# Slot budget of the mixing output projection: which split activation pairs are kept, and where the others are made

A Trainium2 kernel in Tile, reviewed for correctness before it was run.

## The reference

~~~python
import jax, jax.numpy as jnp
from jax import lax
import numpy as np
D_MODEL = 2048
BATCH = 1
SEQ = 256
DEPTH = 1
RET_HEADS = 8
RET_QK_DIM = 128
RET_V_DIM = 256
RET_CHUNK = 128
RET_ROPE_BASE = 10000.0
SWA_Q_HEADS = 32
SWA_KV_HEADS = 8
SWA_HEAD_DIM = 64
SWA_WINDOW = 128
SWA_BLOCK = 128
D_FF = 5632
NORM_EPS = 1e-6
NEG_INF = -1e30
RET_QK_W = RET_HEADS * RET_QK_DIM
RET_V_W = RET_HEADS * RET_V_DIM
SWA_Q_W = SWA_Q_HEADS * SWA_HEAD_DIM
SWA_KV_W = SWA_KV_HEADS * SWA_HEAD_DIM
IN_SIZES = [RET_QK_W, RET_QK_W, RET_V_W, RET_V_W, SWA_Q_W, SWA_KV_W, SWA_KV_W, D_MODEL, D_MODEL]
IN_WIDTH = sum(IN_SIZES)
IN_SPLITS = [int(v) for v in np.cumsum(IN_SIZES)[:-1]]
N_MOD = 9
kernel_name = 'hybrid_retention_swa_macaron_adaln'
def rms_norm(x, gain):
    xf = x.astype(jnp.float32)
    y = xf * lax.rsqrt(jnp.mean(xf * xf, axis=-1, keepdims=True) + NORM_EPS)
    return (y * gain.astype(jnp.float32)).astype(x.dtype)
def modulate(h, shift, scale):
    return h * (1.0 + scale[:, None, :]) + shift[:, None, :]
def swiglu(h, w_gu, w_down):
    gate, up = jnp.split(h @ w_gu, 2, axis=-1)
    return (jax.nn.silu(gate) * up) @ w_down
def rotary(t, pos):
    half = t.shape[-1] // 2
    inv_freq = 1.0 / (RET_ROPE_BASE ** (jnp.arange(half, dtype=jnp.float32) / half))
    ang = pos[:, None] * inv_freq[None, :]
    cos = jnp.cos(ang)[None, :, None, :]
    sin = jnp.sin(ang)[None, :, None, :]
    t1, t2 = t[..., :half], t[..., half:]
    return jnp.concatenate([t1 * cos - t2 * sin, t2 * cos + t1 * sin], axis=-1)
def retention_chunkwise(q, k, v):
    b, s, h, dk = q.shape
    dv = v.shape[-1]
    C = RET_CHUNK
    n = s // C
    log_gamma = jnp.log(1.0 - 2.0 ** (-5.0 - jnp.arange(h, dtype=jnp.float32)))
    idx = jnp.arange(C, dtype=jnp.float32)
    diff = idx[:, None] - idx[None, :]
    intra_decay = jnp.where(diff[None] >= 0,
                            jnp.exp(log_gamma[:, None, None] * jnp.maximum(diff, 0.0)[None]), 0.0)
    k = k * (dk ** -0.5)
    qc = q.reshape(b, n, C, h, dk)
    kc = k.reshape(b, n, C, h, dk)
    vc = v.reshape(b, n, C, h, dv)
    scores = jnp.einsum('bnqhd,bnkhd->bnhqk', qc, kc) * intra_decay[None, None]
    intra = jnp.einsum('bnhqk,bnkhe->bnqhe', scores, vc)
    k_decay = jnp.exp(log_gamma[None, :] * (C - 1.0 - idx[:, None]))
    chunk_kv = jnp.einsum('bnkhd,kh,bnkhe->nbhde', kc, k_decay, vc)
    chunk_decay = jnp.exp(log_gamma * C)[None, :, None, None]
    def step(state, kv):
        return chunk_decay * state + kv, state
    _, prev = lax.scan(step, jnp.zeros((b, h, dk, dv), jnp.float32), chunk_kv)
    q_decay = jnp.exp(log_gamma[None, :] * (idx[:, None] + 1.0))
    cross = jnp.einsum('bnqhd,nbhde->bnqhe', qc, prev) * q_decay[None, None, :, :, None]
    return (intra + cross).reshape(b, s, h, dv)
def swa_with_sinks(q, k, v, sinks):
    b, s, hq, d = q.shape
    hkv = k.shape[2]
    g = hq // hkv
    L = SWA_BLOCK
    n = s // L
    qb = q.reshape(b, n, L, hkv, g, d)
    def band(t):
        tp = jnp.pad(t, ((0, 0), (L, 0), (0, 0), (0, 0)))
        prev = tp[:, :s].reshape(b, n, L, hkv, d)
        cur = t.reshape(b, n, L, hkv, d)
        return jnp.concatenate([prev, cur], axis=2)
    kb, vb = band(k), band(v)
    logits = jnp.einsum('bnqhgd,bnkhd->bnhgqk', qb, kb).astype(jnp.float32) * (d ** -0.5)
    iq = jnp.arange(L)[:, None]
    ik = jnp.arange(2 * L)[None, :]
    rel = iq + L - ik
    blk = jnp.arange(n)[:, None, None]
    valid = (rel >= 0)[None] & (rel < SWA_WINDOW)[None] & (blk * L - L + ik[None] >= 0)
    logits = jnp.where(valid[None, :, None, None], logits, NEG_INF)
    sink = jnp.broadcast_to(sinks.reshape(hkv, g).astype(jnp.float32)[None, None, :, :, None, None],
                            logits.shape[:-1] + (1,))
    probs = jax.nn.softmax(jnp.concatenate([logits, sink], axis=-1), axis=-1)[..., :-1]
    out = jnp.einsum('bnhgqk,bnkhd->bnqhgd', probs.astype(v.dtype), vb)
    return out.reshape(b, s, hq * d)
def token_mixing(h, w_in, w_ret_branch, w_swa_branch, w_out, sinks):
    b, s, _ = h.shape
    rq, rk, rv, rg, sq, sk, sv, gl_ret, gl_swa = jnp.split(h @ w_in, IN_SPLITS, axis=-1)
    pos = jnp.arange(s, dtype=jnp.float32)
    rq = rotary(rq.reshape(b, s, RET_HEADS, RET_QK_DIM).astype(jnp.float32), pos)
    rk = rotary(rk.reshape(b, s, RET_HEADS, RET_QK_DIM).astype(jnp.float32), pos)
    rv = rv.reshape(b, s, RET_HEADS, RET_V_DIM).astype(jnp.float32)
    ro = retention_chunkwise(rq, rk, rv)
    ro = ro * lax.rsqrt(jnp.mean(ro * ro, axis=-1, keepdims=True) + NORM_EPS)
    ro = (jax.nn.silu(rg.astype(jnp.float32)) * ro.reshape(b, s, RET_V_W)).astype(h.dtype)
    y_ret = ro @ w_ret_branch
    so = swa_with_sinks(sq.reshape(b, s, SWA_Q_HEADS, SWA_HEAD_DIM),
                        sk.reshape(b, s, SWA_KV_HEADS, SWA_HEAD_DIM),
                        sv.reshape(b, s, SWA_KV_HEADS, SWA_HEAD_DIM), sinks)
    y_swa = so @ w_swa_branch
    merged = jax.nn.sigmoid(gl_ret) * y_ret + jax.nn.sigmoid(gl_swa) * y_swa
    return merged @ w_out
def setup_inputs(seed: int = 0) -> dict:
    key = jax.random.key(seed)
    ks = jax.random.split(key, 18)
    f32 = jnp.float32
    D = D_MODEL
    def nrm(k, shape, scale):
        return jax.random.normal(k, shape, f32) * scale
    return {
        'x': nrm(ks[0], (BATCH, SEQ, D), 1.0),
        'c': nrm(ks[1], (BATCH, D), 1.0),
        'w_ada': nrm(ks[2], (DEPTH, D, N_MOD * D), 0.5 * D ** -0.5),
        'b_ada': nrm(ks[3], (DEPTH, N_MOD * D), 0.01),
        'norm_ffn1': 1.0 + nrm(ks[4], (DEPTH, D), 0.02),
        'w_ffn1_gu': nrm(ks[5], (DEPTH, D, 2 * D_FF), D ** -0.5),
        'w_ffn1_down': nrm(ks[6], (DEPTH, D_FF, D), D_FF ** -0.5),
        'norm_mix': 1.0 + nrm(ks[7], (DEPTH, D), 0.02),
        'w_in': nrm(ks[8], (DEPTH, D, IN_WIDTH), D ** -0.5),
        'w_ret_branch': nrm(ks[9], (DEPTH, RET_V_W, D), RET_V_W ** -0.5),
        'w_swa_branch': nrm(ks[10], (DEPTH, SWA_Q_W, D), SWA_Q_W ** -0.5),
        'w_out': nrm(ks[11], (DEPTH, D, D), D ** -0.5),
        'sinks': nrm(ks[12], (DEPTH, SWA_Q_HEADS), 1.0),
        'norm_ffn2': 1.0 + nrm(ks[13], (DEPTH, D), 0.02),
        'w_ffn2_gu': nrm(ks[14], (DEPTH, D, 2 * D_FF), D ** -0.5),
        'w_ffn2_down': nrm(ks[15], (DEPTH, D_FF, D), D_FF ** -0.5),
        'norm_final': 1.0 + nrm(ks[16], (D,), 0.02),
    }
def reference(x, c, w_ada, b_ada, norm_ffn1, w_ffn1_gu, w_ffn1_down, norm_mix, w_in,
              w_ret_branch, w_swa_branch, w_out, sinks, norm_ffn2, w_ffn2_gu, w_ffn2_down,
              norm_final):
    b = x.shape[0]
    c_act = jax.nn.silu(c)
    for l in range(DEPTH):
        mod = (c_act @ w_ada[l] + b_ada[l]).reshape(b, N_MOD, D_MODEL)
        h = modulate(rms_norm(x, norm_ffn1[l]), mod[:, 0], mod[:, 1])
        x = x + 0.5 * mod[:, 2][:, None, :] * swiglu(h, w_ffn1_gu[l], w_ffn1_down[l])
        h = modulate(rms_norm(x, norm_mix[l]), mod[:, 3], mod[:, 4])
        x = x + mod[:, 5][:, None, :] * token_mixing(h, w_in[l], w_ret_branch[l], w_swa_branch[l],
                                                      w_out[l], sinks[l])
        h = modulate(rms_norm(x, norm_ffn2[l]), mod[:, 6], mod[:, 7])
        x = x + 0.5 * mod[:, 8][:, None, :] * swiglu(h, w_ffn2_gu[l], w_ffn2_down[l])
    return rms_norm(x, norm_final)
_drawn_inputs = setup_inputs
def setup_inputs(seed=0):
    import zlib
    import numpy as np
    out = dict(_drawn_inputs(seed))
    spreads = {}
    factors = {'b_ada': 6.85,
     'norm_ffn1': 8.0,
     'norm_mix': 8.0,
     'sinks': 64.0,
     'norm_ffn2': 21.86,
     'norm_final': 8.57}
    for name, (base, spread) in spreads.items():
        noise = np.random.default_rng([zlib.crc32(name.encode()), seed]).standard_normal(out[name].shape)
        drawn = base * np.exp(spread * noise) if base else spread * noise
        out[name] = __import__('jax').numpy.asarray(drawn.astype(out[name].dtype))
    for name, factor in factors.items():
        out[name] = (out[name] * factor).astype(out[name].dtype)
    return out
~~~

## The kernel before

This version deadlocked:

~~~text
DeadlockException: Deadlock detected!
Tile gf_16191 (needed by I-16193, InstDMACopy from kernel.py::1322) is waiting for a slot of tag 'hh' of pool 'one' (bufs=1); all of that tag's slots are held by hh_2105_12115.
Tile home_2196_12658 (needed by I-12661, InstTensorCopy from kernel.py::380) is waiting for a slot of tag 'slot' of pool 'slots' (bufs=4); all of that tag's slots are held by home_2103_12113, home_2104_12114, home_2177_12518, home_2184_12559.
Tile raw_2214_12695 (needed by I-12696, InstDMACopy from kernel.py::278) is waiting for a slot of tag 'raw' of pool 'raws' (bufs=4); all of that tag's slots are held by raw_2197_12659, raw_2211_12689, raw_2212_12691, raw_2213_12693.
If the tiles on a line above must be live at the same time, raise bufs= for their tag or give some of them another tag.
  line 1425, in kernel: with _tile.TileContext(nc, schedule_with_timeline_sim=True) as tc:
~~~

Parts that the change does not touch are left out, as marked.

~~~python
from contextlib import ExitStack
import numpy as np
import concourse.bass as bass
import concourse.tile as tile
from concourse import mybir
from concourse._compat import with_exitstack
F32 = mybir.dt.float32
F32R = mybir.dt.float32r
U16 = mybir.dt.uint16
AF = mybir.ActivationFunctionType
ALU = mybir.AluOpType
AX = mybir.AxisListType
PSUM = bass.MemoryType.PSUM
P = 128
S = 256
D = 2048
DFF = 5632
NT = S // P
KD = D // P
KF = DFF // P
CH = 512
KB = 4
EPS = 1e-6
RAWS = 4
EARLY = 8
RH, RDK, RDV = 8, 128, 256
QH, KVH, HD = 32, 8, 64
O_RQ, O_RK, O_RV, O_RG = 0, 1024, 2048, 4096
O_SQ, O_SK, O_SV, O_GR, O_GS = 6144, 8192, 8704, 9216, 11264
C_ID = 0
C_COS = C_ID + P
C_SIN = C_COS + NT * 64
C_MASK = C_SIN + NT * 64
C_DEC = C_MASK + 3 * P
C_END = C_DEC + RH * 2 * P
# ... lines 36 to 89 left out
):
# ... lines 91 to 93 left out
    one = ctx.enter_context(tc.tile_pool(name="one", bufs=1))
    raws = ctx.enter_context(tc.tile_pool(name="raws", bufs=RAWS))
    wsp = ctx.enter_context(tc.tile_pool(name="wsp", bufs=3))
    asp = ctx.enter_context(tc.tile_pool(name="asp", bufs=2))
    slots = ctx.enter_context(tc.tile_pool(name="slots", bufs=4))
    tmp = ctx.enter_context(tc.tile_pool(name="tmp", bufs=5))
    flat = ctx.enter_context(tc.tile_pool(name="flat", bufs=3))
    back = ctx.enter_context(tc.tile_pool(name="back", bufs=4))
    two = ctx.enter_context(tc.tile_pool(name="two", bufs=2))
    psa = ctx.enter_context(tc.tile_pool(name="psa", bufs=4, space=PSUM))
    psm = ctx.enter_context(tc.tile_pool(name="psm", bufs=2, space=PSUM))
    psd = ctx.enter_context(tc.tile_pool(name="psd", bufs=2, space=PSUM))
    HALF = -0.5
# ... lines 107 to 110 left out
    def acc_bank():
        return psa.tile([P, CH], F32, tag="acc", name=nm("pa"))
    def bank():
        return psm.tile([P, CH], F32, tag="ps", name=nm("ps"))
    def side_bank():
        return psd.tile([P, CH], F32, tag="pd", name=nm("pd"))
    def t512():
        return tmp.tile([P, CH], F32, tag="t512", name=nm("t"))
    def a512():
        return t512()
    def slot():
        return slots.tile([P, KD * S], F32, tag="slot", name=nm("slot"))
    def small(n, tag):
        return two.tile([P, n], F32, tag=tag, name=nm(tag))
    small_c = one.tile([P, C_DEC], F32, tag="small_c", name="small_c")
    ident = small_c[:, C_ID : C_ID + P]
    c_row = one.tile([P, D], F32, tag="row", name="c_row")[0:1, :]
# ... lines 128 to 139 left out
    x_sb = one.tile([P, NT, D], F32, tag="x", name="x_sb")
    eps = one.tile([P, 1], F32, tag="eps", name="eps")
# ... lines 142 to 144 left out
    sink_b = one.tile([P, QH], F32, tag="sink", name="sink_b")
    cact = one.tile([P, D], F32, tag="cact", name="cact")
# ... lines 147 to 150 left out
    gains = one.tile([P, 3, KD], F32, tag="gains", name="gains")
    bcols = one.tile([P, 9, KD], F32, tag="bcols", name="bcols")
# ... lines 153 to 171 left out
    modc = one.tile([P, 9, KD], F32, tag="modc", name="modc")
    AQ = 4
# ... lines 174 to 190 left out
    def ada_sums():
        return two.tile([P, KD, AQ], F32, tag="sums", name=nm("sums"))
# ... lines 193 to 203 left out
    def raw_row():
        raw = raws.tile([P, KB, CH], F32, tag="raw", name=nm("raw"))
        return raw.rearrange("p k n -> p (k n)")
    def two_rows(both=None):
        both = slot() if both is None else both
        turn = [both[:, :D], both[:, D:]]
        def place():
            turn.append(turn.pop(0))
            return turn[-1]
        return place
    def conditioning(outputs, place, behind):
        tiles = [(m, k) for m, _, _ in outputs for k in range(KD)]
        held = {}
        step = 0
        for m, gain, row in outputs:
            sums = ada_sums()
            for k in range(KD):
                for q in range(AQ):
                    for i in range(step // AQ, min((step + pace["ahead"]) // AQ + 1, len(tiles))):
                        if i not in held:
                            held[i] = place()
                            ada_load(*tiles[i], held[i])
                    if behind is not None and step < 2 * AQ:
                        with tc.issue_after(behind.ins):
                            ada_pass(k, held[step // AQ], sums, q)
                    else:
                        ada_pass(k, held[step // AQ], sums, q)
                    step += 1
                    if k == KD - 1 and q == AQ - 1:
                        ada_end(m, slice(0, KD), sums, gain)
                        if row is not None:
# ... lines 235 to 240 left out
        nc.scalar.mul(flat, ps[:KD, :P], row)
        nc.gpsimd.dma_start(gate_d[m // 3].rearrange("(k p) -> k p", p=P), flat)
    def gate_row():
        return one.tile([P, D], F32, tag="row", name=nm("row"))
    gate_d = [tc.dram_tile([D], F32, name=f"gate_d{i}") for i in range(3)]
    def gate_load(row, m):
        return nc.gpsimd.dma_start(row, gate_d[m // 3][None, :].broadcast_to([P, D]))
    pace = {"steps": iter(()), "rate": 0.0, "due": 0.0, "behind": None}
    def set_pace(outputs, halves, place, ahead):
        assert next(pace["steps"], None) is None
        pace["steps"] = conditioning(outputs, place, pace["behind"])
        pace["rate"] = len(outputs) * KD * AQ / halves
        pace["due"] = 0.0
        pace["ahead"] = ahead
    def tick():
        pace["due"] += pace["rate"]
        while pace["due"] >= 1.0:
            pace["due"] -= 1.0
            next(pace["steps"], None)
    turns = []
    def turn_step():
        for one_turn in list(turns):
            if next(one_turn, turns) is turns:
                turns.remove(one_turn)
    def soon(one_turn):
        next(one_turn)
        turns.append(one_turn)
    side = []
    def step():
        while side:
            try:
                next(side[0])
                break
            except StopIteration:
                side.pop(0)
    def load(w, kb, c0):
        raw = raws.tile([P, KB, CH], F32, tag="raw", name=nm("raw"))
        nc.sync.dma_start(raw, w[c0 // CH, :, kb * KB : (kb + 1) * KB, :])
        return raw
    def products(banks, ah, al, wh, wl, starts, ends, halves=range(NT)):
        n = ah.shape[1]
        for j in range(n):
            first, last = starts and j == 0, ends and j == n - 1
            for t in halves:
                ts = slice(t * P, (t + 1) * P)
                ps = banks[t]
                nc.tensor.matmul(ps, ah[:, j, ts], wh[:, j, :], start=first, stop=False)
                nc.tensor.matmul(ps, al[:, j, ts], wh[:, j, :], start=False, stop=False)
                newest.append(
                    nc.tensor.matmul(
                        ps, ah[:, j, ts], wl[:, j, :], start=False, stop=last
                    ).ins
                )
                del newest[:-1]
    def split(pool, tag, src, n, hi_engine="act"):
        k = src.shape[1]
        hi = pool.tile([P, 2, n], F32R, tag=tag + "h", name=nm(tag + "h"))[:, :k, :]
        lo = pool.tile([P, 2, n], F32R, tag=tag + "l", name=nm(tag + "l"))[:, :k, :]
        cast.append(nc.scalar.copy(hi, src).ins)
        del cast[:-1]
        low.append(nc.vector.tensor_sub(lo, src, hi.bitcast(F32)).ins)
        del low[:-1]
        return hi, lo
    cast, low, newest = [], [], []
    def pair_tile():
        return asp.tile([P, 2, CH], F32, tag="a", name=nm("a"))
    class Held:
        def __init__(self):
            self.hi = one.tile([P, KD, S], F32R, tag="hh", name=nm("hh"))
            self.lo = one.tile([P, KD, S], F32R, tag="hl", name=nm("hl"))
        def pair(self, k2):
            return self.hi[:, 2 * k2 : 2 * k2 + 2, :], self.lo[:, 2 * k2 : 2 * k2 + 2, :]
    class Whole:
        def __init__(self, tiles):
            self.tiles = tiles
        def pair(self, k2, home=None):
            t = self.tiles[k2 * 2 // KD]
            j = (2 * k2) % KD
            v = t.rearrange("p (k s) -> p k s", s=S)[:, j : j + 2, :]
            if home is None:
                both = pair_tile()
                home = [both[:, i].bitcast(F32R) for i in range(2)]
            hi, lo = (one_half.rearrange("p (k s) -> p k s", k=2) for one_half in home)
            nc.scalar.copy(hi, v)
            nc.vector.tensor_sub(lo, v, hi.bitcast(F32))
            return hi, lo
    class Kept(Whole):
        def __init__(self, tiles, homes):
            super().__init__(tiles)
            self.homes = [
                one_home.rearrange("p i (h n) -> p (i h) n", h=2) for one_home in homes
            ]
            self.made = {}
        def pair(self, k2, home=None):
            if k2 not in self.made:
                both = self.homes[k2 // 4][:, k2 % 4, :].rearrange("p (i n) -> p i n", i=2)
                self.made[k2] = super().pair(k2, [both[:, i] for i in range(2)])
            return self.made[k2]
    def gemm_part(act, w, col0s, banks, kb, KT, ahead=None):
        pairs = [act.pair(kb * 2 + h) for h in range(2)]
        for i, c0 in enumerate(col0s):
            raw = None if ahead else load(w, kb, c0)
            for h in range(2):
                if ahead:
                    wh, wl = ahead[h]
                else:
                    wh, wl = split(wsp, "w", raw[:, 2 * h : 2 * h + 2, :], CH)
                ah, al = pairs[h]
                products(
                    banks[i], ah, al, wh, wl, kb + h == 0, kb * KB + 2 * h + 2 == KT
                )
                tick()
            turn_step()
    def gemm(act, w, col0s, KT=KD, ahead=None):
        banks = [[acc_bank() for _ in range(NT)] for _ in col0s]
        for kb in range(KT // KB):
            gemm_part(act, w, col0s, banks, kb, KT, None if kb else ahead)
            step()
        return banks
    def home_tile():
        return slots.tile([P, 2, KD * P], F32R, tag="slot", name=nm("home"))
    def views_of(home):
        return [home[:, i].rearrange("p (k n) -> p k n", n=CH) for i in range(2)]
    def home_views():
        return views_of(home_tile())
    def at_first_use(make):
        made = []
        def get():
            if not made:
                made.append(make())
            return made[0]
        return get
    def weight(w, kb, c0, home=None):
        raw = load(w, kb, c0)
        def part(h):
            src = raw[:, 2 * h : 2 * h + 2, :]
            if home is None:
                return split(wsp, "w", src, CH)
            hi, lo = (home[i][:, 2 * h : 2 * h + 2, :] for i in range(2))
            nc.scalar.copy(hi, src)
            nc.vector.tensor_sub(lo, src, hi.bitcast(F32))
            return hi, lo
        return part
    def weight_by_parts(w, kb, c0, home=None):
        raw = load(w, kb, c0)
        made = {}
        def high(h):
            if home is None:
                made[h] = [
                    wsp.tile([P, 2, CH], F32R, tag=tag, name=nm(tag)) for tag in ("wh", "wl")
                ]
            else:
                views = home()
                made[h] = [view[:, 2 * h : 2 * h + 2, :] for view in views]
            nc.scalar.copy(made[h][0], raw[:, 2 * h : 2 * h + 2, :])
        def low(h):
            hi, lo = made[h]
            pace["behind"] = nc.vector.tensor_sub(
                lo, raw[:, 2 * h : 2 * h + 2, :], hi.bitcast(F32)
            )
        return high, low, made
    def transpose_to(dest, src_of, n, ps=None):
        ps = ps or bank()
        for j in range(n):
            nc.tensor.transpose(ps[:, j * P : (j + 1) * P], src_of(j), ident)
        nc.any.tensor_copy(dest, ps[:, : n * P])
    def words(t):
        return t.bitcast(U16).rearrange("p (n i) -> p n i", i=2)
    def turn_by_dma(dest, src, pool=flat, tag="flat"):
        held = {}
        def apart():
            planes = pool.tile([P, CH], F32, tag=tag, name=nm("flat"))
            planes = planes.bitcast(U16).rearrange("p (i n) -> p i n", i=2)
            with tc.issue_after(cast[-1]):
                for i in range(2):
                    nc.scalar.copy(planes[:, i, :], words(src)[:, :, i])
            held["planes"] = planes
        def turn():
            turned = back.tile([P, 2, KB, P], U16, tag="back", name=nm("back"))
            nc.sync.dma_start_transpose(
                turned.rearrange("p i k n -> p (i k) n"),
                held["planes"].rearrange("p i n -> p (i n)"),
            )
# ... lines 424 to 442 left out
    def flat_tile():
        return flat.tile([P, CH], F32, tag="flat", name=nm("flat"))
# ... lines 445 to 457 left out
    class Root:
        def __init__(self, ssq, t):
            self.base = mean_of_three(ssq, t)
            self.last = ssq[:, t * 4 + 3 : t * 4 + 4]
# ... lines 462 to 510 left out
        for apart, _, _ in work:
            apart()
        for _ in range(5):
            yield
        for a in range(0, len(work), 2):
            for which in (1, 2):
                yield
                for parts in work[a : a + 2]:
                    parts[which]()
    def later_by_three(work):
        (a0, t0, m0), (a1, t1, m1), (a2, t2, m2), (a3, t3, m3) = work
        yield
        for fs in (
            (a0,), (a1,), (a2,), (), (t0, t1), (t2,), (a3,), (m0,), (m1,), (m2,), (), (t3,),
            (), (m3,),
        ):
            for f in fs:
                f()
            yield
    def later_at_once(work):
        for which, steps in enumerate((4, 1, 0)):
            for parts in work:
                parts[which]()
            for _ in range(steps):
                yield
    def swiglu_up(banks_g, banks_u, tiles, ci, parts=None, by_dma=False):
        k0 = ci * KB
        dest = tiles[k0 // KD].rearrange("p (k s) -> p k s", s=S)
        kk = k0 % KD
        work = []
        for t in range(NT):
            s = t512()
            g, u = banks_g[t], banks_u[t]
            if parts is not None:
                nc.vector.tensor_add(s, g, parts[0][t])
                nc.vector.tensor_add(parts[1][t], u, parts[1][t])
                g, u = s, parts[1][t]
            nc.scalar.activation(s, g, AF.Silu)
            nc.vector.tensor_mul(s, s, u)
            if by_dma:
                work.append(turn_by_dma(dest[:, kk : kk + KB, t * P : (t + 1) * P], s))
                continue
            transpose_to(
                dest[:, kk : kk + KB, t * P : (t + 1) * P],
                lambda j: s[:, j * P : (j + 1) * P],
                KB,
            )
        if work:
            turns.append(later(work))
    def ffn_up(held, w, tiles, first, bg=None, turned=(), ahead=None):
        for ci in range(first, DFF // CH):
            bg = bg or gemm(held, w, [ci * CH])[0]
            bu = gemm(held, w, [DFF + ci * CH], ahead=ahead)[0]
            swiglu_up(bg, bu, tiles, ci, by_dma=ci in turned)
            bg = ahead = None
    ORDERED = {mybir.EngineType.PE, mybir.EngineType.DVE, mybir.EngineType.Activation}
    def spare_of(held):
        return [
            t[:, KD // 2 :, :].rearrange("p (k a) s -> p k (a s)", a=2)
            for t in (held.hi, held.lo)
        ]
    def gated_added_squared(banks, c0, gate, ssq):
        def all_of(t):
            y = t512()
            xs = x_sb[:, t, c0 : c0 + CH]
            nc.vector.tensor_mul(y, banks[t], gate[:, c0 : c0 + CH])
            nc.vector.tensor_add(xs, xs, y)
            square_sum(ssq[:, t * 4 + 3 : t * 4 + 4], xs, flat_tile)
        return all_of
    def down_product(act, w, gate, KT, spare, before, after, parted=False):
        ssq = small(NT * 4, "ssq")
        banks = gemm(act, w, [0, CH], KT=KT)
        for i in range(2):
            for t in range(NT):
                add_gated(banks[i][t], t, i * CH, gate, ssq)
        c0s = [2 * CH, 3 * CH]
        banks = [[acc_bank() for _ in range(NT)] for _ in c0s]
        nb = KT // KB
        for kb in range(nb - 4):
            gemm_part(act, w, c0s, banks, kb, KT)
        with tc.manual_schedule(engines=ORDERED):
            a, b = nb - 2, nb - 1
            kept = isinstance(act, Kept)
            if not kept:
                home = home_tile().rearrange("p i (h n) -> p (i h) n", h=2)
            pairs, late = {}, {}
            def place(kb, h):
                if kept:
                    return None
                if kb >= a:
                    halves = home[:, (kb - a) * 2 + h].rearrange("p (i n) -> p i n", i=2)
                    return [halves[:, i] for i in range(2)]
                if kb == a - 1:
                    return None
                return [back.tile([P, CH], F32R, tag="back", name=nm("back")) for _ in range(2)]
            for kb in (a - 2, a - 1, a, b):
                wt = weight(w, kb, c0s[0])
                pairs[kb] = []
                for h in range(2):
                    pairs[kb].append(act.pair(kb * 2 + h, place(kb, h)))
                    products(
                        banks[0], *pairs[kb][h], *wt(h), kb + h == 0, kb == b and h == 1
                    )
                n = {a - 2: a - 2, a - 1: a, a: b, b: a - 1}[kb]
                wt = weight(
                    w, n, c0s[1], spare if n == a - 2 else None if n < a else home_views()
                )
                late[n] = [(n, h, wt(h)) for h in range(2)]
            steps = [step for kb in (a - 2, a, a - 1, b) for step in late[kb]]
            def last(t, which, to=None, cs=slice(0, CH)):
                to = banks[1] if to is None else to
                for kb, h, (wh, wl) in which:
                    products(
                        to, *pairs[kb][h], wh[:, :, cs], wl[:, :, cs],
                        kb + h == 0, kb == b and h == 1, [t],
                    )
            last(0, steps)
            before()
            root_table()
            for t in range(NT):
                add_gated(banks[0][t], t, c0s[0], gate, ssq)
            c0, y = c0s[1], {}
            if parted:
                cols = [slice(i * CH // 2, (i + 1) * CH // 2) for i in range(2)]
                last_banks = [banks[1][1], side_bank()]
                def half_done(i):
                    cs = cols[i]
                    yh = t512()[:, cs]
                    xs = x_sb[:, 1, c0 + cs.start : c0 + cs.stop]
                    nc.vector.tensor_mul(
                        yh, last_banks[i][:, cs], gate[:, c0 + cs.start : c0 + cs.stop]
                    )
                    nc.vector.tensor_add(xs, xs, yh)
                    dest = ssq[:, 7:8]
                    if i == 0:
                        dest = small(1, "base2")
                    nc.scalar.activation(
                        flat_tile()[:, cs], xs, AF.Square, accum_out=dest
                    )
                    return dest
                after(
                    [Root(ssq, t) for t in range(NT)],
                    (gated_added_squared(banks[1], c0, gate, ssq), half_done),
                    [
                        lambda i=i: last(1, steps, [None, last_banks[i][:, cols[i]]], cols[i])
                        for i in range(2)
                    ],
                )
                return
            def gated(t):
                y[t] = t512()
                nc.vector.tensor_mul(y[t], banks[1][t], gate[:, c0 : c0 + CH])
            def added(t):
                xs = x_sb[:, t, c0 : c0 + CH]
                nc.vector.tensor_add(xs, xs, y[t])
            def squared(t):
                square_sum(
                    ssq[:, t * 4 + 3 : t * 4 + 4], x_sb[:, t, c0 : c0 + CH], flat_tile
                )
            after(
                [Root(ssq, t) for t in range(NT)],
                (gated, added, squared),
                [lambda i=i: last(1, steps[i : i + 1]) for i in range(8)],
            )
    ORDER = """
            w10a tail0 mul0 add0 tail1 sq0 rs0 v0 tail2 q0 r0 n00 n02 t00 tail3 md00
            ma00 n03 h00 tail4 n01 w20a l00 t02 w21a w20d tail5 ma02 md02 w10d t01 tail6
            h02 w21d w11a p000 ma01 l02 md01 tail7 w11d h01 t03 w30a mul1 p020 l01 w31a
            add1 p021 md03 sq1 p010 rs1 v1 ma03 q1 r1 n10 p011 w30d h03 x0a l03 t10 p001
            md10 ma10 n12 h10 p030 n11 l10 t12 t11 ma12 p100 md11 md12 h12 p101 ma11 l12
            w31d p121 h11 l11 p120 n13 t13 p110 md13 ma13 x0d p031 h13 l13 p111 p130 x1a
            p131 x1d
    """.split()
    ON_ACT = (2, 3, 3, 3, 2, 3, 3, 3)
    def into_norm(m_shift, w, c0, c1):
# ... lines 686 to 693 left out
        def after(roots, adding, tail):
# ... lines 695 to 743 left out
            def head(t, kb, h):
                if not banks:
                    banks.extend(acc_bank() for _ in range(NT))
                k2 = kb * 2 + h
                products(
                    banks, *held.pair(k2), *parts[kb, h], k2 == 0, 2 * k2 + 2 == KD, [t]
                )
            whole = {"mul": gated, "add": added, "sq": squared, "tail": lambda i: tail[i]()}
# ... lines 752 to 756 left out
            for word in ORDER:
                name = word.rstrip("0123456789")
                if word[0] in "wx":
                    of, h, low_part = word[:-2], int(word[-2]), word[-1] == "d"
                    wide[of][low_part](h)
                    if low_part and of != "x":
                        parts[int(of[1]), h] = wide[of][2][h]
                elif name in whole:
# ... lines 765 to 771 left out
    part = [slot() for _ in range(3)]
    tiles = [slot(), part[0]]
    ring = [tiles[0][:, :D], tiles[0][:, D:]]
    beside = [pair_tile() for _ in range(2)]
    behind = [[back.tile([P, CH], F32, tag="back", name=nm("back")) for _ in range(NT)] for _ in range(2)]
# ... lines 777 to 803 left out
    first_raw = raws.tile([P, KB, CH], F32, tag="raw", name=nm("raw"))
# ... lines 805 to 914 left out
    def load_blocks(n, ks):
        raw = raws.tile([P, KB, CH], F32, tag="raw", name=nm("raw"))
# ... lines 917 to 919 left out
    def visit(n, ks, ends, ticks=False):
# ... lines 921 to 929 left out
        for raw, part in pieces:
# ... lines 931 to 933 left out
            products(
# ... lines 935 to 938 left out
                wl,
                starts and a == 0,
                b == len(ks) and ends,
            )
            if ticks:
# ... lines 944 to 956 left out
    for g, ks in enumerate(groups):
# ... lines 958 to 964 left out
        for i, n in enumerate(order):
            if g == 0 and n in firsts:
                continue
            visit(n, ks, n not in stay, final)
# ... lines 969 to 974 left out
            else:
                by = (i + 1) * due // last - i * due // last if i < last else i == last
            for _ in range(by + (g == 0 and i == last)):
                next(coming, None)
            if g == 0:
# ... lines 980 to 988 left out
            elif n % 2:
                swiglu_up(
                    banks.pop(n - 1),
                    banks.pop(n),
                    tiles,
                    n // 2,
                    (part_of(n - 1), part_of(n)),
                    n // 2 % 2 == 1,
                )
    gate = gate_row()
    tiles.append(slot())
    row_ring.append(two_rows())
    pace["rate"] = (192 - 32) / 117
    pace["ahead"] = AQ
    ffn_up(held, gu, tiles, EARLY, turned=range(EARLY, DFF // CH))
    gate_in = gate_load(gate, 2)
    wi = w_in[0]
    held, head, ahead, *calls = into_norm(3, wi, O_SK, O_SV)
    down_product(Whole(tiles), dn, gate, KF, spare_of(held), *calls)
    x_d = tc.dram_tile([NT, P, D], F32, name="x_d")
    for t in range(NT):
        nc.gpsimd.dma_start(x_d[t], x_sb[:, t, :])
    soft = one.tile([P, NT * D], F32, tag="x", name="soft")
    planes_of = one.tile([P, D], F32, tag="row", name="planes_of")
    RATE_SOFT, RATE_AFTER = 0.25, 0.95
    row_ring.clear()
    set_pace([(7, 2, None), (6, None, None), (5, None, 1.0)], 192 / 0.95, place_row, 2)
    def rows_beside():
        for _ in range(7):
            yield
        row_ring.append(two_rows(one.tile([P, 2 * D], F32, tag="x", name="rows_x")))
# ... lines 1020 to 1048 left out
    QUADS, HQ = QH // 4, 4
# ... lines 1050 to 1148 left out
    def softmax_heads():
        turned = {}
        for at in range(4 * (QUADS + 1) + 2):
            g, part = divmod(at, 4)
            if part == 0 and g < QUADS:
                quad_weights(g)
            if part == 1 and g >= 2:
                quad_values(g - 2)
            if part == 2 and g >= 1:
                turned[g - 1] = quad_turn()
            if part == 2 and g < QUADS:
                quad_apart()
            if part == 3 and g >= 1:
                quad_together(turned.pop(g - 1))
                if g == QUADS:
                    dec.append(one.tile([P, D], F32, tag="row", name="dec"))
# ... lines 1165 to 1181 left out
    qk = slot().rearrange("p (a h s) -> p a h s", a=2, h=RH)
    kept = set()
    for a, off in ((0, O_RQ), (1, O_RK)):
        for ci in range(2):
            b = in_chunk(off + ci * CH)
            work = []
            for t in range(NT):
# ... lines 1189 to 1210 left out
                )
            soon(later(work, lambda heads=(a, ci): kept.add(heads)))
    vo = slot().rearrange("p (t n) -> p t n", t=NT)
    def retention(h):
        assert {(0, h // 4), (1, h // 4)} <= kept
        ps = side_bank()
        nc.tensor.matmul(
# ... lines 1218 to 1224 left out
        nc.vector.tensor_mul(sc[:, :S], ps[:, :S], dh)
        nc.vector.tensor_mul(sc[:, S : S + P], ps[:, S : S + P], dh[:, :P])
        yield
        hv = slice(h * RDV, (h + 1) * RDV)
        po = side_bank()
        nc.tensor.matmul(po[:, :RDV], sc[:, :P], vo[:, 0, hv], start=True, stop=True)
        nc.tensor.matmul(po[:, RDV:], sc[:, P:S], vo[:, 0, hv], start=True, stop=False)
        nc.tensor.matmul(
            po[:, RDV:], sc[:, S : S + P], vo[:, 1, hv], start=False, stop=True
        )
        v = small(NT, "rvar")
        junk = a512()
        for t in range(NT):
            nc.scalar.activation(
                junk[:, t * RDV : (t + 1) * RDV],
                po[:, t * RDV : (t + 1) * RDV],
                AF.Square,
                accum_out=v[:, t : t + 1],
            )
        nc.vector.tensor_scalar(
            out=v, in0=v, scalar1=1.0 / RDV, scalar2=EPS, op0=ALU.mult, op1=ALU.add
        )
        r = rsqrt(v, NT)
        for t in range(NT):
            nc.vector.tensor_scalar(
                out=vo[:, t, hv],
                in0=po[:, t * RDV : (t + 1) * RDV],
                scalar1=r[:, t : t + 1],
                scalar2=None,
                op0=ALU.mult,
            )
        yield
    for ci in range(4):
        b = in_chunk(O_RV + ci * CH)
        for t in range(NT):
            nc.any.tensor_copy(vo[:, t, ci * CH : (ci + 1) * CH], b[t])
        side += [retention(h) for h in (2 * ci, 2 * ci + 1)]
    def gates(p):
        sg = slot().rearrange("p (g i t n) -> p g i t n", g=2, i=2, t=NT)
        for g, off in ((0, O_GR), (1, O_GS)):
            for i in range(2):
                b = in_chunk(off + (2 * p + i) * CH)
                for t in range(NT):
                    nc.scalar.activation(sg[:, g, i, t, :], b[t], AF.Sigmoid)
        return sg
    first = gates(0)
    while side:
        step()
    rot = slot().rearrange("p (k s) -> p k s", s=S)
    for ci in range(4):
        b = in_chunk(O_RG + ci * CH)
        work = []
        for t in range(NT):
            u = t512()
            nc.scalar.activation(u, b[t], AF.Silu)
            nc.vector.tensor_mul(u, u, vo[:, t, ci * CH : (ci + 1) * CH])
            work.append(turn_by_dma(rot[:, ci * 4 : ci * 4 + 4, t * P : (t + 1) * P], u))
        soon(later(work, quick=ci == 3))
    gate = gate_row()
    mt = slot().rearrange("p (k s) -> p k s", s=S)
    a_ret = Whole([rot.rearrange("p k s -> p (k s)")])
    a_swa = Whole([qo.rearrange("p k s -> p (k s)")])
    for p in range(2):
        sg = first if p == 0 else gates(p)
        c0s = [(2 * p + i) * CH for i in range(2)]
        for g, a, w in ((1, a_swa, w_swa_branch), (0, a_ret, w_ret_branch)):
            assert g == 1 or not turns
            banks = gemm(a, w[0], c0s)
            for i in range(2):
                for t in range(NT):
                    nc.vector.tensor_mul(sg[:, g, i, t, :], sg[:, g, i, t, :], banks[i][t])
        work = []
        for i in range(2):
            for t in range(NT):
                m = sg[:, 0, i, t, :]
                nc.vector.tensor_add(m, m, sg[:, 1, i, t, :])
                k0 = (2 * p + i) * KB
                dest = mt[:, k0 : k0 + KB, t * P : (t + 1) * P]
                if p == 0 or i == 1:
                    work.append(turn_by_dma(dest, m, tmp, "t512"))
                    continue
                transpose_to(dest, lambda j: m[:, j * P : (j + 1) * P], KB)
        soon(later_by_pairs(work) if p == 0 else later_at_once(work))
    gate_load(gate, 5)
    x_sb = one.tile([P, NT, D], F32, tag="x", name="x_sb")
    for t in range(NT):
        nc.gpsimd.dma_start(x_sb[:, t, :], x_d[t])
    a_m = Kept([mt.rearrange("p k s -> p (k s)")], [home_tile() for _ in range(2)])
    held, head, ahead, *calls = into_norm(6, w_ffn2_gu[0], 0, DFF)
    down_product(a_m, w_out[0], gate, KD, spare_of(held), *calls)
    gate = gate_row()
    tiles = [slot() for _ in range(3)]
    set_pace([(8, None, 0.5)], 150, two_rows(), AQ)
    pace["due"] = -5.0
    ffn_up(held, w_ffn2_gu[0], tiles, 0, head, range(DFF // CH), ahead)
    gf = one.tile([P, KD * S], F32, tag="hh", name="gf")[:, :D]
    spare = one.tile([P, 2, KD * P], F32R, tag="hl", name="spare")
    nc.gpsimd.dma_start(gf, norm_final[None, :].broadcast_to([P, D]))
    gate_load(gate, 8)
    def final(roots, adding, tail):
        whole, half_done = adding
        for t in range(NT):
            o = [t512() for _ in range(4)]
            def scaled(ci, part=slice(0, CH)):
                cs = slice(ci * CH + part.start, ci * CH + part.stop)
                to = o[ci][:, part]
                if ci != 1:
                    nc.vector.tensor_mul(to, x_sb[:, t, cs], gf[:, cs])
                else:
                    nc.vector.scalar_tensor_tensor(
                        out=to, in0=x_sb[:, t, cs], scalar=HALF, in1=gf[:, cs],
                        op0=ALU.mult, op1=ALU.mult,
                    )
            for ci in range(3):
                scaled(ci)
            if t == 0:
                whole(t)
                for f in tail:
                    f()
                scaled(3)
            else:
                first = half_done(0)
                scaled(3, slice(0, CH // 2))
                base = roots[t].base
                nc.vector.scalar_tensor_tensor(
                    out=base, in0=first, scalar=1.0 / D, in1=base, op0=ALU.mult, op1=ALU.add
                )
                half_done(1)
                scaled(3, slice(CH // 2, CH))
            r = roots[t].all()
            for ci in range(4):
                if ci != 1:
                    nc.vector.tensor_scalar(
                        out=o[ci], in0=o[ci], scalar1=r, scalar2=HALF,
                        op0=ALU.mult, op1=ALU.mult,
                    )
                else:
                    nc.scalar.mul(o[ci], o[ci], r)
                queue = nc.scalar if ci % 2 else nc.sync
                queue.dma_start(out[0, t * P : (t + 1) * P, ci * CH : (ci + 1) * CH], o[ci])
    down_product(
        Whole(tiles), w_ffn2_down[0], gate, KF, views_of(spare), lambda: None, final, True
    )
_INS = [
    "x",
    "c",
    "w_ada",
    "b_ada",
    "norm_ffn1",
    "w_ffn1_gu",
    "w_ffn1_down",
    "norm_mix",
    "w_in",
    "w_ret_branch",
    "w_swa_branch",
    "w_out",
    "sinks",
    "norm_ffn2",
    "w_ffn2_gu",
    "w_ffn2_down",
    "norm_final",
]
_BY_CHUNK = [
    "w_ffn1_gu",
    "w_ffn1_down",
    "w_in",
    "w_ret_branch",
    "w_swa_branch",
    "w_out",
    "w_ffn2_gu",
    "w_ffn2_down",
]
_OUTS = [((1, S, D), "float32")]
def kernel(**inputs):
    import numpy as _np
# ... lines 1400 to 1413 left out
    for name, v in given.items():
        a = _np.ascontiguousarray(v)
        arrays[f"in_{name}_dram"] = a
        args.append(
            nc.dram_tensor(
# ... lines 1419 to 1421 left out
    for i, (shape, dtype) in enumerate(_OUTS):
        dt = _mybir.dt.from_np(_np.dtype(dtype))
        args.append(nc.dram_tensor(f"out_{i}_dram", shape, dt, kind="ExternalOutput").ap())
# ... lines 1425 to 1430 left out
~~~

## The change

The output projection after token mixing should reuse split activation pairs across its two column passes without holding more `slot` tiles than the pool has. `Kept` now keeps only the upper four pairs (`k2` 4 to 7) in one home tile. The lower four are made afresh from `mt` on each pass, the second time in the `back` and `asp` tiles that the first FFN's down product already uses. This should leave a slot for the weights that `into_norm` prepares during the tail.

~~~diff
--- before.py
+++ after.py
@@ -324,17 +324,17 @@
             nc.scalar.copy(hi, v)
             nc.vector.tensor_sub(lo, v, hi.bitcast(F32))
             return hi, lo
     class Kept(Whole):
-        def __init__(self, tiles, homes):
+        def __init__(self, tiles, home):
             super().__init__(tiles)
-            self.homes = [
-                one_home.rearrange("p i (h n) -> p (i h) n", h=2) for one_home in homes
-            ]
+            self.home = home.rearrange("p i (h n) -> p (i h) n", h=2)
             self.made = {}
         def pair(self, k2, home=None):
+            if k2 < 4:
+                return super().pair(k2, home)
             if k2 not in self.made:
-                both = self.homes[k2 // 4][:, k2 % 4, :].rearrange("p (i n) -> p i n", i=2)
+                both = self.home[:, k2 - 4, :].rearrange("p (i n) -> p i n", i=2)
                 self.made[k2] = super().pair(k2, [both[:, i] for i in range(2)])
             return self.made[k2]
     def gemm_part(act, w, col0s, banks, kb, KT, ahead=None):
         pairs = [act.pair(kb * 2 + h) for h in range(2)]
@@ -594,9 +594,9 @@
             if not kept:
                 home = home_tile().rearrange("p i (h n) -> p (i h) n", h=2)
             pairs, late = {}, {}
             def place(kb, h):
-                if kept:
+                if kept and kb >= a:
                     return None
                 if kb >= a:
                     halves = home[:, (kb - a) * 2 + h].rearrange("p (i n) -> p i n", i=2)
                     return [halves[:, i] for i in range(2)]
@@ -1308,9 +1308,9 @@
     gate_load(gate, 5)
     x_sb = one.tile([P, NT, D], F32, tag="x", name="x_sb")
     for t in range(NT):
         nc.gpsimd.dma_start(x_sb[:, t, :], x_d[t])
-    a_m = Kept([mt.rearrange("p k s -> p (k s)")], [home_tile() for _ in range(2)])
+    a_m = Kept([mt.rearrange("p k s -> p (k s)")], home_tile())
     held, head, ahead, *calls = into_norm(6, w_ffn2_gu[0], 0, DFF)
     down_product(a_m, w_out[0], gate, KD, spare_of(held), *calls)
     gate = gate_row()
     tiles = [slot() for _ in range(3)]
~~~

## The check

The check is the build for the chip, then a run in the instruction-level simulator with its race detector on. The run must end, and the outputs must be finite and agree with the reference within bounds. The ways it can end:

A. it passes
B. a data race: two accesses to the same memory (SBUF, PSUM or DRAM) that nothing orders, a PSUM bank conflict among them
C. a semaphore race: a wait that different increments can meet, or an increment or clear that is not ordered with a wait and can change what the wait sees
D. deadlock or hang: instructions wait on each other for ever, whether the build finds the cycle, the simulator stops, or the run times out
E. NaN or inf turns up in an output or on the way
F. wrong values: finite, but they differ from the reference by more than the check allows
G. a read of memory that was never written or still holds another tile's data, or an access out of bounds
H. the build refuses the kernel: no space, an operand or instruction that the hardware rules do not allow, or a check of the builder such as low-precision accumulation
I. the chip stops the program with an error

## The review, before the run

**Slots, the resource that ran out.** Tag `slot` has four buffers. In the reported deadlock they were two `Kept` homes plus `home_2177` and `home_2184`. Those two are seven names apart, which matches the `home_views()` calls at `kb = 1` and `kb = 2`. `home_2196` comes after the last split of `kb = 3`, directly before `raw_2197`, and waits at the copy in `weight`. It is therefore a fifth home, asked for in `before()`. The waits on `raw` and on `hh` follow from that one.

With the change, KT = 16 gives `nb = 4`, `a = 2`, `b = 3`. The holders over time are:
- First pass: `mt`, the single home (first written at `pair(4)`), and whatever remains of `sg` and `rot`. Those two end with the p = 1 products and the plane copies.
- `kb = 1`: `pair(2)` and `pair(3)` read `mt` for the last time. Then the first `home_views()` is written, making three at most.
- `kb = 2`: the second `home_views()`, four at most even if `mt` is not yet released.
- `before()`: the fifth request takes `mt`'s slot. Every reader of `mt` stands earlier on ACT and DVE and needs nothing later.

During the tail the holders are the kept home, two weight homes and the `before()` home. The first FFN's `down_product` has the same four, with `tiles[2]` in the part of `mt`, and the build got past that one. `steps` runs `a-2, a, a-1, b`, so one weight home is free after `tail3`, before `w20a`. The other weight home and the kept home are free after `tail7`, before `w30a`.

**`back` and `asp`.** For `kb = 0`, `place` falls through to two `back` tiles per half, four in all, equal to `bufs=4`. The p = 1 `turned` tiles also use that tag. `later_at_once` yields four times, turns, yields once and merges, so its merge is at the fifth `turn_step()` of the first gemm's eight. That is before the manual block and before `kb = 3` reads k 12 to 15. For `kb = 1`, `place` returns `None`, so two `pair_tile()`s hold both `asp` buffers, the first until `tail4` and the second until `tail5`. The first FFN holds both tags the same way under the same `ORDER`. In the first gemm pass, pairs 0 to 3 rotate through `asp` as any `Whole` does.

**Indices and shapes.** `kb >= a` means `k2 >= 4`, which matches `if k2 < 4` and `self.home[:, k2 - 4, :]`. The home becomes [128, 4, 1024], each pair [128, 2, 512], and each half [128, 2, 256] inside `Whole.pair`. `back` tiles are [128, 512] F32R and take the same rearrange. In the kept case `home` in `down_product` is undefined, but `if kept and kb >= a: return None` guards its only use.

**Ordering and stale data.** The kept pairs are written once, in the first gemm, and only read afterwards. The lower pairs come from `mt` by the same copy and subtraction both times. Tile orders all of these accesses, and the manual block fixes only the engine order. No semaphore is written by hand.

**Initialised data.** All eight pairs are written before any product reads them, and the part of `mt` that a pair reads is merged before that pair is made.

**Numerics.** Each pair has the same high and low parts as before, and the order of accumulation is unchanged.

**Space and rules.** No pool grows and no tag gets a larger tile. The F32R outputs are produced by the same instructions as elsewhere.

**After this product.** The FFN2 phase takes three `tiles` slots and one ring slot as the homes end. The final `down_product` then needs `home` (after `tiles[0]` ends at `kb = 3`) and two weight homes, beside `tiles[2]`. That fits in four. In `final`, four `o` tiles plus one `t512` equal `tmp`'s five.

**Least trust.** The tail of this second `down_product`, inside `manual_schedule`, has exactly four slots, four `back`, two `asp` and three `wsp` buffers with none to spare. Part of `into_norm` is not shown. The previous version also never reached the simulator, so code after this point has no result behind it. The match with the first FFN is what closes the doubt.

Chances: A 0.82, B 0.02, C 0.01, D 0.09, E 0.01, F 0.02, G 0.01, H 0.02, I 0.00.

Forecast: A

## The result

The version read memory that it had not written, or went out of bounds.

~~~text
RuntimeError: Attempt to read data for psum tensor pd_3078_17842 (id: 406) accessed memory that's potentially conflicting with
  - pd_3075_17835 (line 116, id: 404)
~~~

## The repair

A later version passed the same check. Against the failing version:

~~~diff
--- before.py
+++ after.py
@@ -330,31 +330,30 @@
             self.home = home.rearrange("p i (h n) -> p (i h) n", h=2)
             self.made = {}
         def pair(self, k2, home=None):
             if k2 < 4:
                 return super().pair(k2, home)
             if k2 not in self.made:
                 both = self.home[:, k2 - 4, :].rearrange("p (i n) -> p i n", i=2)
                 self.made[k2] = super().pair(k2, [both[:, i] for i in range(2)])
             return self.made[k2]
-    def gemm_part(act, w, col0s, banks, kb, KT, ahead=None):
+    def gemm_part(act, w, col0s, banks, kb, KT, ahead=None, close=None):
         pairs = [act.pair(kb * 2 + h) for h in range(2)]
         for i, c0 in enumerate(col0s):
             raw = None if ahead else load(w, kb, c0)
             for h in range(2):
                 if ahead:
                     wh, wl = ahead[h]
                 else:
                     wh, wl = split(wsp, "w", raw[:, 2 * h : 2 * h + 2, :], CH)
                 ah, al = pairs[h]
-                products(
-                    banks[i], ah, al, wh, wl, kb + h == 0, kb * KB + 2 * h + 2 == KT
-                )
+                ends = kb * KB + 2 * h + 2 == KT or (i == close and h == 1)
+                products(banks[i], ah, al, wh, wl, kb + h == 0, ends)
                 tick()
             turn_step()
     def gemm(act, w, col0s, KT=KD, ahead=None):
         banks = [[acc_bank() for _ in range(NT)] for _ in col0s]
         for kb in range(KT // KB):
             gemm_part(act, w, col0s, banks, kb, KT, None if kb else ahead)
             step()
         return banks
     def home_tile():
@@ -489,18 +488,20 @@
     def parts_of_h(held, k, h):
         h = h.rearrange("p (k s) -> p k s", s=S)
         nc.scalar.copy(held.hi[:, k : k + 2, :], h)
         nc.vector.tensor_sub(held.lo[:, k : k + 2, :], h, held.hi[:, k : k + 2, :].bitcast(F32))
     def add_gated(bank, t, c0, gate, ssq):
         y = t512()
         xs = x_sb[:, t, c0 : c0 + CH]
         nc.vector.tensor_mul(y, bank, gate[:, c0 : c0 + CH])
         nc.vector.tensor_add(xs, xs, y)
+        if ssq is None:
+            return
         ci = c0 // CH
         square_sum(ssq[:, t * 4 + ci : t * 4 + ci + 1], xs)
     def later(work, then=None, quick=False):
         (a0, t0, m0), (a1, t1, m1) = work
         order = [a0, a1, None, None, None, t0, t1, None, m0]
         for f in order[:7] + order[7 + quick :]:
             yield
             if f is not None:
                 f()
@@ -563,37 +564,33 @@
             bu = gemm(held, w, [DFF + ci * CH], ahead=ahead)[0]
             swiglu_up(bg, bu, tiles, ci, by_dma=ci in turned)
             bg = ahead = None
     ORDERED = {mybir.EngineType.PE, mybir.EngineType.DVE, mybir.EngineType.Activation}
     def spare_of(held):
         return [
             t[:, KD // 2 :, :].rearrange("p (k a) s -> p k (a s)", a=2)
             for t in (held.hi, held.lo)
         ]
-    def gated_added_squared(banks, c0, gate, ssq):
-        def all_of(t):
-            y = t512()
-            xs = x_sb[:, t, c0 : c0 + CH]
-            nc.vector.tensor_mul(y, banks[t], gate[:, c0 : c0 + CH])
-            nc.vector.tensor_add(xs, xs, y)
-            square_sum(ssq[:, t * 4 + 3 : t * 4 + 4], xs, flat_tile)
-        return all_of
     def down_product(act, w, gate, KT, spare, before, after, parted=False):
         ssq = small(NT * 4, "ssq")
         banks = gemm(act, w, [0, CH], KT=KT)
         for i in range(2):
             for t in range(NT):
                 add_gated(banks[i][t], t, i * CH, gate, ssq)
         c0s = [2 * CH, 3 * CH]
         banks = [[acc_bank() for _ in range(NT)] for _ in c0s]
         nb = KT // KB
         for kb in range(nb - 4):
-            gemm_part(act, w, c0s, banks, kb, KT)
+            gemm_part(act, w, c0s, banks, kb, KT, close=1 if parted and kb == nb - 5 else None)
+        if parted:
+            for t in range(NT):
+                add_gated(banks[1][t], t, c0s[1], gate, None)
+            banks[1] = [acc_bank() for _ in range(NT)]
         with tc.manual_schedule(engines=ORDERED):
             a, b = nb - 2, nb - 1
             kept = isinstance(act, Kept)
             if not kept:
                 home = home_tile().rearrange("p i (h n) -> p (i h) n", h=2)
             pairs, late = {}, {}
             def place(kb, h):
                 if kept and kb >= a:
                     return None
@@ -614,51 +611,50 @@
                 n = {a - 2: a - 2, a - 1: a, a: b, b: a - 1}[kb]
                 wt = weight(
                     w, n, c0s[1], spare if n == a - 2 else None if n < a else home_views()
                 )
                 late[n] = [(n, h, wt(h)) for h in range(2)]
             steps = [step for kb in (a - 2, a, a - 1, b) for step in late[kb]]
             def last(t, which, to=None, cs=slice(0, CH)):
                 to = banks[1] if to is None else to
                 for kb, h, (wh, wl) in which:
+                    starts = kb == a - 2 and h == 0 if parted else kb + h == 0
                     products(
                         to, *pairs[kb][h], wh[:, :, cs], wl[:, :, cs],
-                        kb + h == 0, kb == b and h == 1, [t],
+                        starts, kb == b and h == 1, [t],
                     )
             last(0, steps)
             before()
             root_table()
             for t in range(NT):
                 add_gated(banks[0][t], t, c0s[0], gate, ssq)
             c0, y = c0s[1], {}
             if parted:
                 cols = [slice(i * CH // 2, (i + 1) * CH // 2) for i in range(2)]
-                last_banks = [banks[1][1], side_bank()]
+                ends = [banks[1][1], bank()]
                 def half_done(i):
                     cs = cols[i]
                     yh = t512()[:, cs]
                     xs = x_sb[:, 1, c0 + cs.start : c0 + cs.stop]
                     nc.vector.tensor_mul(
-                        yh, last_banks[i][:, cs], gate[:, c0 + cs.start : c0 + cs.stop]
+                        yh, ends[i][:, cs], gate[:, c0 + cs.start : c0 + cs.stop]
                     )
                     nc.vector.tensor_add(xs, xs, yh)
-                    dest = ssq[:, 7:8]
-                    if i == 0:
-                        dest = small(1, "base2")
+                    dest = small(1, "base2") if i == 0 else ssq[:, 7:8]
                     nc.scalar.activation(
                         flat_tile()[:, cs], xs, AF.Square, accum_out=dest
                     )
                     return dest
                 after(
                     [Root(ssq, t) for t in range(NT)],
-                    (gated_added_squared(banks[1], c0, gate, ssq), half_done),
+                    (lambda t: add_gated(banks[1][t], t, c0, gate, ssq), half_done),
                     [
-                        lambda i=i: last(1, steps, [None, last_banks[i][:, cols[i]]], cols[i])
+                        lambda i=i: last(1, steps, [None, ends[i][:, cols[i]]], cols[i])
                         for i in range(2)
                     ],
                 )
                 return
             def gated(t):
                 y[t] = t512()
                 nc.vector.tensor_mul(y[t], banks[1][t], gate[:, c0 : c0 + CH])
             def added(t):
                 xs = x_sb[:, t, c0 : c0 + CH]
~~~

## Which parts matter

Each of these was run through the same check:

- only the part of the repair at lines 339 to 339 (from `def gemm_part(act, w, col0s, banks, kb, KT, ahead=None):`) of the failing version: read memory that it had not written, or went out of bounds, as before
- the repair without its part at lines 572 to 579 (from `def gated_added_squared(banks, c0, gate, ssq):`) of the failing version: passed the check
- the repair without its part at lines 590 to 625 (from `gemm_part(act, w, c0s, banks, kb, KT)`) of the failing version: read memory that it had not written, or went out of bounds ("RuntimeError: Attempt to read data for psum tensor ps_3078_17842 (id: 406) accessed memory that's potentially conflicting with /   - ps_2267_12976 (line 114, id: 347)")

## Why

The fault lies in the `parted` branch of `down_product`, which the change does not touch. Only the last product takes it, `down_product(Whole(tiles), w_ffn2_down[0], gate, KF, ..., final, True)`. The earlier build stopped on a deadlock before any simulation. With the slots freed, the simulator ran as far as this code.

For that call KT = KF = 44, so `nb` = 11, `a` = 9 and `b` = 10. `for kb in range(nb - 4)` accumulates kb 0 to 6 into `banks[1][1]`, over all 512 columns. The remaining blocks reach that bank later, through `last`, in the order of `for kb in (a - 2, a, a - 1, b)`: 7, 9, 8, 10.

The parted branch splits these by columns, with `last_banks = [banks[1][1], side_bank()]`. Half 0 (columns 0 to 255) continues in the old bank and is correct. Half 1 (columns 256 to 511) goes to a fresh `side_bank()`. `last` passes `kb + h == 0` as the start flag. Since kb is at least 7, that is never true.

All 48 matmuls of half 1 (8 steps, 2 values of j, 3 products) therefore accumulate without a start, in a tile nothing has begun. The slot still holds the earlier `pd` tile's data, and the simulator names it: `pd_3078_17842` against `pd_3075_17835`. The message does not say whether an accumulating matmul or a later reader raised it. The accumulating matmul comes first in code order.

There is a second error at the same place. The sums of kb 0 to 6 for these columns stay in `banks[1][1][:, 256:512]`. `half_done(1)` reads only `last_banks[1][:, cs]`, so 28 of the 44 K tiles would be lost even from a clean bank. Setting the start flag alone would remove the stale read and leave wrong values (not run).

The repair cures both errors. `close=1 if parted and kb == nb - 5 else None` ends the group of the second column block at kb 6, through `ends = ... or (i == close and h == 1)` in `gemm_part`. `add_gated(banks[1][t], t, c0s[1], gate, None)` adds that gated partial to `x_sb`. The gate multiplies each element, so adding the two gated parts gives the same sum up to rounding. The `None` skips the square sum, which must wait for the complete x. `banks[1]` is then replaced by new banks, and `starts = kb == a - 2 and h == 0 if parted else kb + h == 0` starts each half at its first step.

The runs of parts agree:
- Without lines 590 to 625 (the `close` call, the early add, the new banks, the new start) the same kind of read fails. The message now names `ps_3078_17842`, the same name number under the `ps` prefix. This ties the failing tile to the `last_banks` line, and shows that moving from `side_bank()` to `bank()` does not cure it.
- The part at line 339, the new parameter, changes nothing alone.
- Removing `gated_added_squared` is cleanup; without that part the repair still passes.

Whether the move to `bank()` is needed beside the rest was not run.

The change to `Kept` does not cause this failure; its lines remain as they were in the passing version.

## On a chip

It would do harm on a chip. By the Trainium skill's page "PSUM — Partial Sum Buffer", a matmul without the start flag adds to whatever the bank holds wherever the written-bit is set and raises no error, so stale data could enter the sum. By the code, the sums of kb 0 to 6 for these columns are lost in any case, so the output would be wrong there.

## The review in hindsight

The review noted that code after the second `down_product` "has no result behind it", but checked only resources there: "The final `down_product` then needs `home` ... That fits in four." The start flags and the banks of the parted branch were never traced.

"Numerics. Each pair has the same high and low parts as before, and the order of accumulation is unchanged" is true of the change, but the previous version had never been simulated, so being unchanged did not show the result to be right. "All eight pairs are written before any product reads them" considered operands only, not PSUM destinations.

The deciding lines are printed. `last_banks = [banks[1][1], side_bank()]` makes a new accumulator, and `kb + h == 0` inside `last` is its only start condition. With `nb` = 11, `last` begins at kb 7, so that condition is false at every step, and the earlier seven blocks sit in the other bank. G received 0.01.

The slot account reached the right conclusion: this version was built and simulated as far as the PSUM read, so the reported deadlock was gone.

## What to carry to other kernels

When a version clears a deadlock found at build, everything the simulator never reached is untested, so review that code as new and not only the lines of the change. For each PSUM tile, find the matmul that starts its group and evaluate the start condition with the real loop bounds. When an accumulation moves part-way to a bank in which no other group is open, its first matmul there should carry the start flag, and the partial sum left in the old bank must be read and added. If another group is open in that bank, a start there also clears that group's written-bits in the quadrants it writes, so check for that first.
